# A change to a kernel

A Trainium2 kernel in Tile. Each change is traced through the code before it is run; then its result is given, and at the end why.

## The inputs

From the reference program:

~~~python
D_MODEL = 1024
BATCH = 1
SEQ = 1024
DEPTH = 1
MIX_WIDTH = D_MODEL
ATTN_WIDTH = MIX_WIDTH // 2
CONV_WIDTH = MIX_WIDTH - ATTN_WIDTH
DIFF_HEAD_DIM = 64
V_HEAD_DIM = 2 * DIFF_HEAD_DIM
N_ATTN_HEADS = ATTN_WIDTH // V_HEAD_DIM
CONV_KERNEL = 31
FFN_HIDDEN = ((-(-8 * D_MODEL // 3) + 255) // 256) * 256
PLE_DIM = 256
Q_BLOCK = 128
IN_COLS = 3 * ATTN_WIDTH + 2 * CONV_WIDTH
EPS = 1e-6
kernel_name = "hybrid_diffattn_conformer_conv_block"
_drawn_inputs = setup_inputs
def setup_inputs(seed: int = 0) -> dict:
    key = jax.random.key(seed)
    ks = jax.random.split(key, 24)
    f32 = jnp.float32
    def nrm(k, shape, scale):
        return jax.random.normal(k, shape, f32) * scale
    def gain(k, shape):
        return 1.0 + 0.05 * jax.random.normal(k, shape, f32)
    L = DEPTH
    return {
        "x": nrm(ks[0], (BATCH, SEQ, D_MODEL), 1.0),
        "p": nrm(ks[1], (DEPTH, BATCH, SEQ, PLE_DIM), 1.0),
        "attn_norm": gain(ks[2], (L, D_MODEL)),
        "w_in": nrm(ks[3], (L, D_MODEL, IN_COLS), D_MODEL ** -0.5),
        "q_norm": gain(ks[4], (L, DIFF_HEAD_DIM)),
        "k_norm": gain(ks[5], (L, DIFF_HEAD_DIM)),
        "lambda_q1": nrm(ks[6], (L, DIFF_HEAD_DIM), 0.1),
        "lambda_k1": nrm(ks[7], (L, DIFF_HEAD_DIM), 0.1),
        "lambda_q2": nrm(ks[8], (L, DIFF_HEAD_DIM), 0.1),
        "lambda_k2": nrm(ks[9], (L, DIFF_HEAD_DIM), 0.1),
        "head_norm": gain(ks[10], (L, V_HEAD_DIM)),
        "conv_w": nrm(ks[11], (L, CONV_KERNEL, CONV_WIDTH), CONV_KERNEL ** -0.5),
        "conv_b": nrm(ks[12], (L, CONV_WIDTH), 0.02),
        "conv_ln_g": gain(ks[13], (L, CONV_WIDTH)),
        "conv_ln_b": nrm(ks[14], (L, CONV_WIDTH), 0.02),
        "w_out": nrm(ks[15], (L, MIX_WIDTH, D_MODEL), MIX_WIDTH ** -0.5),
        "ffn_norm": gain(ks[16], (L, D_MODEL)),
        "w_gate": nrm(ks[17], (L, D_MODEL, FFN_HIDDEN), D_MODEL ** -0.5),
        "w_up": nrm(ks[18], (L, D_MODEL, FFN_HIDDEN), D_MODEL ** -0.5),
        "w_down": nrm(ks[19], (L, FFN_HIDDEN, D_MODEL), FFN_HIDDEN ** -0.5),
        "ple_norm": gain(ks[20], (L, D_MODEL)),
        "w_ple_gate": nrm(ks[21], (L, D_MODEL, D_MODEL), D_MODEL ** -0.5),
        "w_ple_proj": nrm(ks[22], (L, PLE_DIM, D_MODEL), PLE_DIM ** -0.5),
    }
def setup_inputs(seed=0):
    import zlib
    import numpy as np
    out = dict(_drawn_inputs(seed))
    spreads = {}
    factors = {'lambda_q1': 184.04,
     'lambda_k2': 200.0,
     'conv_b': 4.334,
     'conv_ln_g': 2.72,
     'conv_ln_b': 7.948,
     'ple_norm': 26.15,
     'q_norm': 4.344,
     'k_norm': 3.82,
     'head_norm': 2.886,
     'lambda_k1': 8.0,
     'ffn_norm': 2.883}
    for name, (base, spread) in spreads.items():
        noise = np.random.default_rng([zlib.crc32(name.encode()), seed]).standard_normal(out[name].shape)
        drawn = base * np.exp(spread * noise) if base else spread * noise
        out[name] = __import__('jax').numpy.asarray(drawn.astype(out[name].dtype))
    for name, factor in factors.items():
        out[name] = (out[name] * factor).astype(out[name].dtype)
    return out
~~~

## The kernel

This version passes the check below.

~~~python
import math
from contextlib import ExitStack, contextmanager
import concourse.bass as bass
import concourse.tile as tile
from concourse import mybir
from concourse._compat import with_exitstack
F32 = mybir.dt.float32
F32R = mybir.dt.float32r
BF16 = mybir.dt.bfloat16
AF = mybir.ActivationFunctionType
ALU = mybir.AluOpType
AX = mybir.AxisListType
PSUM = bass.MemoryType.PSUM
DRAM = bass.MemoryType.DRAM
P = 128
S = 1024
D = 1024
NT = S // P
KT = D // P
HID = 2816
NHID = HID // P
NH = 4
HD = 64
CW = 512
NCT = CW // P
TAPS = 31
PAD = TAPS // 2
PLE = 256
EPS = 1e-6
LAM_INIT = 0.8 - 0.6 * math.exp(-0.3 * 0)
VSCALE = 2.0 ** -10
SLOPES = [2.0 ** (-8.0 * (h + 1) / NH) for h in range(NH)]
NB = 16
CDELAY = 400
LNDELAY = 0
ND0 = 22
ND3 = 18
OTB = 4
@with_exitstack
def hybrid_block(ctx: ExitStack, tc: tile.TileContext, I, out):
    nc = tc.nc
    dma = nc.sync.dma_start
    const = ctx.enter_context(tc.tile_pool(name="const", bufs=1))
    dram = ctx.enter_context(tc.tile_pool(name="dram", bufs=1, space=DRAM))
    def f32(ap):
        return ap.bitcast(F32)
    def psum_pool(name):
        return tc.tile_pool(name=name, bufs=1, space=PSUM, reuse_waits="tile")
    def sb_pool(name, side=None):
        return tc.tile_pool(name=name, bufs=1, side=side, reuse_waits="tile")
    def split(h, l, src, eng_h=None, eng_l=None):
        if eng_h is None:
            nc.scalar.copy(h, src)
        else:
            eng_h.tensor_copy(h, src)
        (eng_l or nc.vector).tensor_sub(l, src, f32(h))
    def mm3(ps, lh, ll, rh, rl, first, last):
        nc.tensor.matmul(ps, lh, rh, start=first, stop=False)
        nc.tensor.matmul(ps, lh, rl, start=False, stop=False)
        nc.tensor.matmul(ps, ll, rh, start=False, stop=last)
    @contextmanager
    def later(n):
        keep = tc.cur_priority
        tc.cur_priority = keep + n
        yield
        tc.cur_priority = keep
    qh_d = [dram.tile([NH * P, 512], F32R, name=f"qh_d{c}") for c in range(2)]
    ql_d = [dram.tile([NH * P, 512], F32R, name=f"ql_d{c}") for c in range(2)]
    kh_d = dram.tile([NH * P, S], F32R, name="kh_d")
    kl_d = dram.tile([NH * P, S], F32R, name="kl_d")
    vh_d = dram.tile([S, CW], F32R, name="vh_d")
    vl_d = dram.tile([S, CW], F32R, name="vl_d")
    bias_d = dram.tile([(NH + 1) * NB, S], F32R, name="bias_d")
    ident = const.tile([P, P], F32, name="ident")
    mhalf = const.tile([P, 4], F32, name="mhalf")
    nc.gpsimd.memset(mhalf, -0.5)
    def rstd_of(ss, scale, n, pool, name):
        ms = pool.tile([P, n], F32, name=name + "_ms", tag="st_ms", bufs=4)
        nc.gpsimd.tensor_scalar(ms, ss, scale, EPS, ALU.mult, ALU.add)
        r = pool.tile([P, n], F32, name=name + "_r", tag="st_r", bufs=4)
        nc.gpsimd.tensor_tensor(r, ms, mhalf[:, 0:1].broadcast_to([P, n]) if n > 4 else mhalf[:, :n], ALU.pow)
        return r
    def norm_transpose(xt, gain, t, hT, lT, pool, pp, name, xn):
        junk = pool.tile([P, D], BF16, name=name + "_junk", tag="njunk", bufs=1)
        ss = pool.tile([P, 1], F32, name=name + "_ss", tag="nss", bufs=3)
        nc.scalar.activation(junk, xt, AF.Square, accum_out=ss)
        r = rstd_of(ss, 1.0 / D, 1, pool, name)
        nc.vector.scalar_tensor_tensor(xn, xt, r, gain, ALU.mult, ALU.mult)
        half, tt = t // 4, t % 4
        for g in range(2):
            tp = pp.tile([P, 4, P], F32, name=f"{name}_tp{g}", tag="tp", bufs=2)
            for k in range(4):
                kt = 4 * g + k
                nc.tensor.transpose(tp[:, k, :], xn[:, kt * P:(kt + 1) * P], ident)
            ts_ = slice(tt * P, (tt + 1) * P)
            split(hT[half][g][:, :, ts_], lT[half][g][:, :, ts_], tp)
    def load_w(pool, raw_src, shape, name, nraw, nhl, eng_l=None):
        rawp, pool = pool
        raw = rawp.tile(shape, F32, name=name + "_raw", tag="raw", bufs=nraw)
        dma(raw, raw_src)
        h = pool.tile(shape, F32R, name=name + "_h", tag="whl", bufs=nhl)
        l = pool.tile(shape, F32R, name=name + "_l", tag="whl", bufs=nhl)
        split(h, l, raw, None, eng_l)
        return h, l
    def w_set(pool, src, c0, name, kt=KT, nraw=3, nhl=12, eng_l=None):
        res = {}
        def load(g):
            res[g] = load_w(pool, src[:, 2 * g:2 * g + 2, c0:c0 + 512], [P, 2, 512], f"{name}{g}", nraw, nhl, eng_l)
        def get(k):
            return res[k // 2][0][:, k % 2, :], res[k // 2][1][:, k % 2, :]
        return load, get
    right = ctx.enter_context(ExitStack())
    cvy = right.enter_context(sb_pool("cvy", side="right"))
    ps1 = psum_pool("ps1").__enter__()
    es1 = ExitStack()
    hp = es1.enter_context(sb_pool("hp"))
    p1m = es1.enter_context(sb_pool("p1m"))
    wp1 = es1.enter_context(sb_pool("wp1"))
    es1r = ExitStack()
    cv = es1r.enter_context(sb_pool("cv", side="right"))
    gain1 = p1m.tile([P, D], F32, name="gain1")
    hT = [[hp.tile([P, 4, 512], F32R, name=f"hT{i}{g}") for g in range(2)] for i in range(2)]
    lT = [[hp.tile([P, 4, 512], F32R, name=f"lT{i}{g}") for g in range(2)] for i in range(2)]
    x = I["x"][0]
    w_in = I["w_in"][0].rearrange("(k p) c -> p k c", p=P)
    def proj_tok(ps, t, ws):
        half, tt = t // 4, t % 4
        a = slice(tt * P, (tt + 1) * P)
        for k in range(KT):
            wh, wl = ws(k)
            mm3(ps, hT[half][k // 4][:, k % 4, a], lT[half][k // 4][:, k % 4, a], wh, wl, k == 0, k == KT - 1)
    wv_load, wv = w_set((wp1, wp1), w_in, 2 * CW, "wv", eng_l=nc.gpsimd)
    def v_tile(t):
        ps = ps1.tile([P, 512], F32, name=f"pv{t}", tag="mm", bufs=6)
        proj_tok(ps, t, wv)
        vh = p1m.tile([P, CW], F32R, name=f"vh{t}", tag="nat", bufs=6)
        vl = p1m.tile([P, CW], F32R, name=f"vl{t}", tag="nat", bufs=6)
        nc.scalar.activation(vh, ps, AF.Copy, scale=VSCALE)
        nc.vector.scalar_tensor_tensor(vl, ps, VSCALE, f32(vh), ALU.mult, ALU.subtract)
        dma(f32(vh_d[t * P:(t + 1) * P, :]), f32(vh))
        dma(f32(vl_d[t * P:(t + 1) * P, :]), f32(vl))
    for t in range(NT):
        xt = cvy.tile([P, D], F32, name=f"x{t}", tag="y", bufs=4)
        dma(xt, x[t * P:(t + 1) * P, :])
        if t == 0:
            dma(ident, I["c_ident"])
            dma(gain1, I["attn_norm"].to_broadcast([P, D]))
        if t < 4:
            wv_load(t)
        xn = cv.tile([P, D], F32, name=f"xn{t}", tag="pr", bufs=2)
        norm_transpose(xt, gain1, t, hT, lT, p1m, ps1, f"n1_{t}", xn)
        if t >= 3:
            for i in range(4) if t == 3 else (t,):
                v_tile(i)
    vec = cv.tile([16, P], F32, name="vec", tag="sg", bufs=2)
    dma(vec[0:4, :], I["conv_b"][0].rearrange("(j p) -> j p", p=P))
    dma(vec[4:8, :], I["conv_ln_g"][0].rearrange("(j p) -> j p", p=P))
    dma(vec[8:12, :], I["conv_ln_b"][0].rearrange("(j p) -> j p", p=P))
    dma(vec[12:13, :], I["head_norm"])
    for i, n in ((13, "q_norm"), (14, "k_norm")):
        for m in range(2):
            dma(vec[i:i + 1, m * HD:(m + 1) * HD], I[n])
    dma(vec[15:16, :], I["head_norm"])
    cwt = cv.tile([TAPS, CW], F32, name="cwt", tag="sg", bufs=2)
    dma(cwt, I["conv_w"][0])
    vtp = ps1.tile([P, 4, P], F32, name="vtp", tag="tp", bufs=2)
    nc.tensor.transpose(vtp[:, 0, 0:16], vec, ident[:16, :16])
    cols = const.tile([P, 16], F32, name="cols")
    nc.vector.tensor_copy(cols, vtp[:, 0, 0:16])
    ctp = ps1.tile([P, 4, P], F32, name="ctp", tag="tp", bufs=2)
    for j in range(NCT):
        nc.tensor.transpose(ctp[:, j, 0:TAPS], cwt[:, j * P:(j + 1) * P], ident[:TAPS, :TAPS])
    cw = cv.tile([P, NCT, TAPS], F32, name="cw")
    nc.vector.tensor_copy(cw, ctp[:, :, 0:TAPS])
    convb, lng, lnb, hng = cols[:, 0:4], cols[:, 4:8], cols[:, 8:12], cols[:, 12:13]
    qg = const.tile([P, 1], F32, name="qg")
    nc.vector.tensor_scalar_mul(qg, cols[:, 13:14], HD ** -0.5)
    kg = cols[:, 14:15]
    lamt = cv.tile([P, 4, HD], F32, name="lamt", tag="sg", bufs=2)
    for i, n in enumerate(("lambda_q1", "lambda_k1", "lambda_q2", "lambda_k2")):
        dma(lamt[:, i, :], I[n].to_broadcast([P, HD]))
    lamp = cv.tile([P, 2, HD], F32, name="lamp", tag="sg", bufs=2)
    for i in range(2):
        nc.vector.tensor_mul(lamp[:, i, :], lamt[:, 2 * i, :], lamt[:, 2 * i + 1, :])
    lams = const.tile([P, 2], F32, name="lams")
    nc.vector.tensor_reduce(lams, lamp, AX.X, ALU.add)
    lame = const.tile([P, 2], F32, name="lame")
    nc.scalar.activation(lame, lams, AF.Exp)
    neglam = const.tile([P, 1], F32, name="neglam")
    nc.vector.tensor_sub(neglam, lame[:, 1:2], lame[:, 0:1])
    nc.vector.tensor_scalar_add(neglam, neglam, -LAM_INIT)
    bt = cv.tile([(NH + 1) * NB, S], F32, name="bt", tag="pr", bufs=2)
    dma(bt, I["c_bias"])
    btr = cv.tile([(NH + 1) * NB, S], F32R, name="btr", tag="pr", bufs=2)
    nc.vector.tensor_copy(btr, bt)
    dma(f32(bias_d), f32(btr))
    dist = cv.tile([P, P], F32, name="dist", tag="sg", bufs=2)
    dma(dist, I["c_dist"])
    identb = const.tile([P, P], BF16, name="identb")
    nc.vector.tensor_copy(identb, ident)
    distb = const.tile([P, NH, P], BF16, name="distb")
    for h in range(NH):
        nc.vector.tensor_scalar_mul(distb[:, h, :], dist, -SLOPES[h])
    ys = []
    def conv_tile(j, ndve, delay):
        ca, cg = 3 * CW + j * P, 4 * CW + j * P
        wa = load_w((wp1, wp1), w_in[:, :, ca:ca + P], [P, KT, P], f"wa{j}", 3, 12, nc.gpsimd)
        wg = load_w((wp1, wp1), w_in[:, :, cg:cg + P], [P, KT, P], f"wg{j}", 3, 12, nc.gpsimd)
        u = cv.tile([P, S + 2 * PAD], F32, name=f"u{j}", tag="u", bufs=3)
        nc.gpsimd.memset(u[:, 0:PAD], 0.0)
        nc.gpsimd.memset(u[:, PAD + S:], 0.0)
        for half in range(2):
            pa = ps1.tile([P, 512], F32, name=f"pa{j}{half}", tag="mm", bufs=6)
            pg = ps1.tile([P, 512], F32, name=f"pg{j}{half}", tag="mm", bufs=6)
            for ps, (wh, wl) in ((pg, wg), (pa, wa)):
                for k in range(KT):
                    mm3(ps, wh[:, k, :], wl[:, k, :], hT[half][k // 4][:, k % 4, :], lT[half][k // 4][:, k % 4, :],
                        k == 0, k == KT - 1)
            sg = cv.tile([P, 512], F32, name=f"sg{j}{half}", tag="sg", bufs=2)
            nc.scalar.activation(sg, pg, AF.Sigmoid)
            nc.vector.tensor_mul(u[:, PAD + half * 512:PAD + (half + 1) * 512], pa, sg)
        y = cvy.tile([P, S], F32, name=f"y{j}", tag="y", bufs=4)
        ys.append(y)
        y2 = cv.tile([P, S], F32, name=f"z{j}", tag="z", bufs=1)
        with later(delay):
            nc.scalar.activation(y2, u[:, 0:S], AF.Identity, scale=cw[:, j, 0:1], bias=convb[:, j:j + 1])
            nd, np_ = list(range(1, ndve + 1)), list(range(ndve + 1, TAPS))
            k0 = nd[0]
            nc.vector.tensor_scalar_mul(y, u[:, k0:k0 + S], cw[:, j, k0:k0 + 1])
            for i in range(1, max(len(nd), len(np_) + 1)):
                if i < len(nd):
                    k = nd[i]
                    nc.vector.scalar_tensor_tensor(y, u[:, k:k + S], cw[:, j, k:k + 1], y, ALU.mult, ALU.add)
                if i <= len(np_):
                    k = np_[i - 1]
                    pr = cv.tile([P, S], F32, name=f"pr{j}_{k}", tag="pr", bufs=2)
                    nc.scalar.activation(pr, u[:, k:k + S], AF.Copy, scale=cw[:, j, k:k + 1])
                    nc.gpsimd.tensor_add(y2, y2, pr)
            nc.gpsimd.tensor_add(y, y, y2)
    def qk_proj(nm, c0, g, hd, ld):
        load, ws = w_set((wp1, wp1), w_in, c0, "w" + nm, eng_l=nc.vector)
        for i in range(4):
            load(i)
        for t in range(NT):
            ps = ps1.tile([P, 512], F32, name=f"p{nm}{t}", tag="mm", bufs=6)
            proj_tok(ps, t, ws)
            sq = p1m.tile([P, 512], F32, name=f"sq{nm}{t}", tag="sq", bufs=6)
            nc.scalar.activation(sq, ps, AF.Square)
            ss = p1m.tile([P, 8], F32, name=f"ss{nm}{t}", tag="qss", bufs=4)
            nc.vector.tensor_reduce(ss, sq.rearrange("p (a b) -> p a b", b=HD), AX.X, ALU.add)
            r = rstd_of(ss, 1.0 / HD, 8, p1m, f"r{nm}{t}")
            qn = p1m.tile([P, 8, HD], F32, name=f"n{nm}{t}", tag="sq", bufs=6)
            nc.vector.tensor_mul(qn, ps.rearrange("p (a b) -> p a b", b=HD), r.unsqueeze(2).broadcast_to([P, 8, HD]))
            tp = ps1.tile([P, 4, P], F32, name=f"t{nm}{t}", tag="tp", bufs=2)
            for h in range(NH):
                nc.tensor.transpose(tp[:, h, :], qn[:, 2 * h:2 * h + 2, :], ident)
            qh = p1m.tile([P, NH, P], F32R, name=f"{nm}h{t}", tag="nat", bufs=6)
            ql = p1m.tile([P, NH, P], F32R, name=f"{nm}l{t}", tag="nat", bufs=6)
            nc.scalar.activation(qh, tp, AF.Copy, scale=g)
            nc.vector.scalar_tensor_tensor(ql, tp, g, f32(qh), ALU.mult, ALU.subtract)
            for dst, src in ((hd, qh), (ld, ql)):
                c0 = t * P % dst[0].shape[1]
                dma(f32(dst[t // 4][:, c0:c0 + P]).rearrange("(h p) s -> p h s", p=P), f32(src))
    def conv_ln(tq):
        yns = []
        ynp = cv.tile([P, 2, CW], F32, name=f"yn{tq}", tag="pr", bufs=2)
        for t in (2 * tq, 2 * tq + 1):
            tp = ps1.tile([P, 4, P], F32, name=f"ytp{t}", tag="mm", bufs=6)
            for j in range(NCT):
                nc.tensor.transpose(tp[:, j, :], ys[j][:, t * P:(t + 1) * P], ident)
            yn = ynp[:, t % 2, :]
            nc.scalar.copy(yn, tp.rearrange("p a b -> p (a b)"))
            st = p1m.tile([P, 6], F32, name=f"yst{t}", tag="yst", bufs=2)
            nc.vector.bn_stats(st, yn)
            mv = p1m.tile([P, 2], F32, name=f"ymv{t}", tag="ymv", bufs=2)
            nc.vector.bn_aggr(mv, st)
            r = rstd_of(mv[:, 1:2], 1.0, 1, p1m, f"yr{t}")
            nc.vector.tensor_scalar(yn, yn, mv[:, 0:1], r, ALU.subtract, ALU.mult)
            yns.append(yn)
        for jj in range(2):
            tp = ps1.tile([P, 2, 2 * P], F32, name=f"ytb{tq}{jj}", tag="mm", bufs=6)
            for j2 in range(2):
                j = 2 * jj + j2
                for tt in range(2):
                    nc.tensor.transpose(tp[:, j2, tt * P:(tt + 1) * P], yns[tt][:, j * P:(j + 1) * P], ident)
            cs = slice(2 * tq * P, (2 * tq + 2) * P)
            for j2 in range(2):
                j = 2 * jj + j2
                nc.scalar.activation(ys[j][:, cs], tp[:, j2, :], AF.Identity, scale=lng[:, j:j + 1], bias=lnb[:, j:j + 1])
    conv_tile(0, ND0, CDELAY)
    conv_tile(1, ND0, CDELAY)
    conv_tile(2, ND0, CDELAY)
    conv_tile(3, ND3, CDELAY)
    qk_proj("k", CW, kg, [kh_d, kh_d], [kl_d, kl_d])
    qk_proj("q", 0, qg, qh_d, ql_d)
    with later(LNDELAY):
        for tq in range(4):
            conv_ln(tq)
    es1.close()
    es1r.close()
    ps1.release()
    mixes = ExitStack()
    mcp = mixes.enter_context(sb_pool("mcp", side="right"))
    map_ = mixes.enter_context(sb_pool("map"))
    ps2 = psum_pool("ps2").__enter__()
    es2 = ExitStack()
    wtp = es2.enter_context(sb_pool("wtp"))
    a2 = es2.enter_context(sb_pool("a2"))
    ep = es2.enter_context(sb_pool("ep"))
    hk, hv, qp = [None, None], [None, None], [None, None]
    hv[1] = es2.enter_context(sb_pool("hv1"))
    qp[0] = es2.enter_context(sb_pool("qp0"))
    hk[1] = es2.enter_context(sb_pool("hk1"))
    hk[0] = es2.enter_context(sb_pool("hk0"))
    hv[0] = es2.enter_context(sb_pool("hv0"))
    qp[1] = es2.enter_context(sb_pool("qp1"))
    def act_set(pool, name):
        r = [[None, None], [None, None]]
        for i in range(2):
            for w in range(2):
                r[w][i] = pool.tile([P, 4, 512], F32R, name=f"{name}{'hl'[w]}{i}", tag="act", bufs=4)
        return r
    mA = act_set(map_, "mA")
    mC = act_set(mcp, "mC")
    def conv_silu():
        for half in range(2):
            cs = slice(half * 512, (half + 1) * 512)
            for j in range(NCT):
                sl = a2.tile([P, 512], F32, name=f"ysl{half}{j}", tag="ot", bufs=OTB)
                nc.scalar.activation(sl, ys[j][:, cs], AF.Silu)
                split(mC[0][half][:, j, :], mC[1][half][:, j, :], sl, nc.vector, nc.gpsimd)
    for h in range(NH):
        ka = hk[h % 2].tile([P, 2, S], F32R, name=f"ka{h}", tag="ka")
        kb = hk[h % 2].tile([HD + NB, 2, S], F32R, name=f"kb{h}", tag="kb")
        khs = f32(kh_d[h * P:(h + 1) * P, :]).rearrange("(m d) s -> d m s", m=2)
        kls = f32(kl_d[h * P:(h + 1) * P, :]).rearrange("(m d) s -> d m s", m=2)
        dma(f32(ka[0:HD]), khs)
        dma(f32(ka[HD:P]), kls)
        dma(f32(kb[0:HD]), khs)
        for m in range(2):
            dma(f32(kb[HD:HD + NB, m, :]), f32(bias_d[NH * NB:(NH + 1) * NB, :]))
        vh = hv[h % 2].tile([P, NT, P], F32R, name=f"avh{h}", tag="avh")
        vl = hv[h % 2].tile([P, NT, P], F32R, name=f"avl{h}", tag="avl")
        for c in range(2):
            cs = slice(c * 512, (c + 1) * 512)
            qa = qp[c].tile([P, 2, 512], F32R, name=f"qa{h}{c}", tag="qa")
            qb = qp[c].tile([HD + NB, 2, 512], F32R, name=f"qb{h}{c}", tag="qb")
            qhs = f32(qh_d[c][h * P:(h + 1) * P, :]).rearrange("(m d) s -> d m s", m=2)
            qls = f32(ql_d[c][h * P:(h + 1) * P, :]).rearrange("(m d) s -> d m s", m=2)
            dma(f32(qa[0:HD]), qhs)
            dma(f32(qa[HD:P]), qhs)
            dma(f32(qb[0:HD]), qls)
            for m in range(2):
                dma(f32(qb[HD:HD + NB, m, :]), f32(bias_d[h * NB:(h + 1) * NB, cs]))
            if c == 0:
                for dst, src in ((vh, vh_d), (vl, vl_d)):
                    dma(f32(dst), f32(src[:, h * P:(h + 1) * P]).rearrange("(t p) e -> p t e", p=P))
            r0 = a2.tile([P, 4], F32, name=f"r0{h}{c}", tag="r0", bufs=2)
            av = ps2.tile([P, 512], F32, name=f"av{h}{c}", tag="av", bufs=1)
            for pr_ in range(2):
                wth = wtp.tile([P, NT, 2 * P], F32R, name=f"wth{h}{c}{pr_}", tag="wth", bufs=2)
                wtl = wtp.tile([P, NT, 2 * P], F32R, name=f"wtl{h}{c}{pr_}", tag="wtl", bufs=2)
                for ti in range(2):
                    tt = 2 * pr_ + ti
                    t = 4 * c + tt
                    ts_ = slice(tt * P, (tt + 1) * P)
                    es, sums = [], []
                    for m in range(2):
                        sp = ps2.tile([P, S], F32, name=f"s{h}{t}{m}", tag="S", bufs=2)
                        for kc in range(2):
                            o = sp[:, kc * 512:(kc + 1) * 512]
                            diag = t // 4 == kc
                            nc.tensor.matmul(o, qa[:, m, ts_], ka[:, m, kc * 512:(kc + 1) * 512], start=True, stop=False)
                            nc.tensor.matmul(o, qb[:, m, ts_], kb[:, m, kc * 512:(kc + 1) * 512], start=False, stop=not diag)
                            if diag:
                                nc.tensor.matmul(sp[:, t * P:(t + 1) * P], identb, distb[:, h, :], start=False, stop=True)
                        nm = a2.tile([P, 1], F32, name=f"nm{h}{t}{m}", tag="nm", bufs=6)
                        nc.vector.tensor_reduce(nm, sp, AX.X, ALU.max, negate=True)
                        e = ep.tile([P, S], F32, name=f"e{h}{t}{m}", tag=f"e{m}", bufs=3 - m)
                        s = a2.tile([P, 1], F32, name=f"sm{h}{t}{m}", tag="sm", bufs=8)
                        nc.scalar.activation(e, sp, AF.Exp, bias=nm, accum_out=s)
                        es.append(e)
                        sums.append(s)
                    nc.vector.reciprocal(r0[:, tt:tt + 1], sums[0])
                    rs1 = a2.tile([P, 1], F32, name=f"rs{h}{t}", tag="rs", bufs=4)
                    nc.vector.reciprocal(rs1, sums[1])
                    cf = a2.tile([P, 1], F32, name=f"cf{h}{t}", tag="cf", bufs=4)
                    nc.vector.tensor_scalar(cf, sums[0], rs1, neglam, ALU.mult, ALU.mult)
                    nc.gpsimd.tensor_scalar(es[1], es[1], cf, 1.0, ALU.mult, ALU.mult)
                    nc.gpsimd.tensor_add(es[0], es[0], es[1])
                    for g in range(2):
                        tp = ps2.tile([P, 4, P], F32, name=f"wt{h}{t}{g}", tag="tp", bufs=2)
                        for k in range(4):
                            kt = 4 * g + k
                            nc.tensor.transpose(tp[:, k, :], es[0][:, kt * P:(kt + 1) * P], ident)
                        a = slice(ti * P, (ti + 1) * P)
                        split(wth[:, 4 * g:4 * g + 4, a], wtl[:, 4 * g:4 * g + 4, a], tp)
                o = av[:, pr_ * 2 * P:(pr_ + 1) * 2 * P]
                for kt in range(NT):
                    mm3(o, vh[:, kt, :], vl[:, kt, :], wth[:, kt, :], wtl[:, kt, :], kt == 0, kt == NT - 1)
            c1 = a2.tile([P, 4], F32, name=f"c1{h}{c}", tag="c1", bufs=2)
            nc.vector.tensor_scalar_mul(c1, r0, 1.0 / VSCALE)
            c2 = a2.tile([P, 4], F32, name=f"c2{h}{c}", tag="c2", bufs=2)
            nc.vector.scalar_tensor_tensor(c2, c1, 1.0 / P, c1, ALU.mult, ALU.mult)
            ot = a2.tile([P, 512], F32, name=f"ot{h}{c}", tag="ot", bufs=OTB)
            nc.scalar.copy(ot, av)
            hn = ps2.tile([P, 4, P], F32, name=f"hn{h}{c}", tag="hn", bufs=1)
            for tt in range(4):
                nc.tensor.transpose(hn[:, tt, :], ot[:, tt * P:(tt + 1) * P], ident)
            on = a2.tile([P, 4, P], F32, name=f"on{h}{c}", tag="ot", bufs=OTB)
            nc.scalar.copy(on, hn)
            ss = a2.tile([P, 4], F32, name=f"hss{h}{c}", tag="hss", bufs=2)
            for tt in range(4):
                junk = a2.tile([P, P], BF16, name=f"hj{h}{c}{tt}", tag="hj", bufs=1)
                nc.scalar.activation(junk, on[:, tt, :], AF.Square, accum_out=ss[:, tt:tt + 1])
            nc.vector.tensor_mul(ss, ss, c2)
            nc.vector.tensor_scalar_add(ss, ss, EPS)
            sc = a2.tile([P, 4], F32, name=f"hsc{h}{c}", tag="hsc", bufs=2)
            nc.gpsimd.tensor_tensor(sc, ss, mhalf, ALU.pow)
            nc.vector.scalar_tensor_tensor(sc, sc, 1.0 - LAM_INIT, c1, ALU.mult, ALU.mult)
            nc.vector.tensor_mul(on, on, sc.unsqueeze(2).broadcast_to([P, 4, P]))
            hb = ps2.tile([P, 4, P], F32, name=f"hb{h}{c}", tag="hn", bufs=1)
            for tt in range(4):
                nc.tensor.transpose(hb[:, tt, :], on[:, tt, :], ident)
            hbf = hb.rearrange("p a b -> p (a b)")
            nc.scalar.activation(mA[0][c][:, h, :], hbf, AF.Copy, scale=hng)
            nc.vector.scalar_tensor_tensor(mA[1][c][:, h, :], hbf, hng, f32(mA[0][c][:, h, :]), ALU.mult, ALU.subtract)
    conv_silu()
    es2.close()
    ps2.release()
    ps3 = psum_pool("ps3").__enter__()
    es3 = ExitStack()
    wp = es3.enter_context(sb_pool("wp", side="right"))
    t5 = es3.enter_context(sb_pool("t5", side="right"))
    rawp = es3.enter_context(sb_pool("rawp", side="right"))
    sp3 = es3.enter_context(sb_pool("sp3", side="right"))
    xp = es3.enter_context(sb_pool("xp", side="right"))
    NHL = 11
    def kmaj(a, b):
        return lambda w, half, k: (a if k < 4 else b)[w][half][:, k % 4, :]
    def norm_set(name):
        a, b = act_set(map_, name + "a"), act_set(mcp, name + "b")
        hT = [[a[0][i], b[0][i]] for i in range(2)]
        lT = [[a[1][i], b[1][i]] for i in range(2)]
        return hT, lT, kmaj(a, b)
    x1 = xp.tile([P, NT, D], F32, name="x1")
    w_out = I["w_out"][0].rearrange("(k p) c -> p k c", p=P)
    gain2 = sp3.tile([P, D], F32, name="gain2", tag="gain", bufs=1)
    dma(gain2, I["ffn_norm"].to_broadcast([P, D]))
    mT = kmaj(mA, mC)
    h2 = None
    korder = [4, 5, 6, 7, 0, 1, 2, 3]
    for ch in range(2):
        cs = slice(ch * 512, (ch + 1) * 512)
        load, ws = w_set((rawp, wp), w_out, ch * 512, f"wo{ch}", nraw=2, nhl=NHL)
        for g in (2, 3, 0, 1):
            load(g)
        for t in range(NT):
            half, tt = t // 4, t % 4
            a = slice(tt * P, (tt + 1) * P)
            xt = t5.tile([P, 512], F32, name=f"xr{ch}{t}", tag="t512", bufs=4)
            dma(xt, x[t * P:(t + 1) * P, cs])
            ps = ps3.tile([P, 512], F32, name=f"po{ch}{t}", tag="mm", bufs=6)
            for i, k in enumerate(korder):
                wh, wl = ws(k)
                mm3(ps, mT(0, half, k)[:, a], mT(1, half, k)[:, a], wh, wl, i == 0, i == KT - 1)
            nc.vector.tensor_add(x1[:, t, cs], ps, xt)
            if ch == 1:
                if h2 is None:
                    h2T, l2T, h2 = norm_set("h2")
                xn = sp3.tile([P, D], F32, name=f"n2_{t}_xn", tag="xin", bufs=2)
                norm_transpose(x1[:, t, :], gain2, t, h2T, l2T, sp3, ps3, f"n2_{t}", xn)
    es4 = ExitStack()
    gp = es4.enter_context(sb_pool("gp"))
    wgs = I["w_gate"][0].rearrange("(k p) c -> p k c", p=P)
    wus = I["w_up"][0].rearrange("(k p) c -> p k c", p=P)
    wds = I["w_down"][0]
    for grp in range(NHID // 2):
        gts = []
        for i in range(2):
            f = 2 * grp + i
            fs = slice(f * P, (f + 1) * P)
            wg = load_w((rawp, wp), wgs[:, :, fs], [P, KT, P], f"fg{f}", 2, NHL)
            wu = load_w((rawp, wp), wus[:, :, fs], [P, KT, P], f"fu{f}", 2, NHL)
            gh = gp.tile([P, S], F32R, name=f"gh{f}", tag="gh", bufs=4)
            gl = cvy.tile([P, S], F32R, name=f"gl{f}", tag="y", bufs=4)
            for half in range(2):
                hs = slice(half * 512, (half + 1) * 512)
                pg = ps3.tile([P, 512], F32, name=f"fpg{f}{half}", tag="mm", bufs=6)
                pu = ps3.tile([P, 512], F32, name=f"fpu{f}{half}", tag="mm", bufs=6)
                for ps, (wh, wl) in ((pg, wg), (pu, wu)):
                    for k in range(KT):
                        mm3(ps, wh[:, k, :], wl[:, k, :], h2(0, half, k), h2(1, half, k), k == 0, k == KT - 1)
                sg = t5.tile([P, 512], F32, name=f"fsg{f}{half}", tag="t512", bufs=4)
                nc.scalar.activation(sg, pg, AF.Silu)
                gm = t5.tile([P, 512], F32, name=f"fgm{f}{half}", tag="t512", bufs=4)
                nc.vector.tensor_mul(gm, pu, sg)
                split(gh[:, hs], gl[:, hs], gm)
            gts.append((gh, gl))
        wd = []
        for i in range(2):
            f = 2 * grp + i
            wd.append(load_w((rawp, wp), wds[f * P:(f + 1) * P, :], [P, D], f"fd{f}", 2, NHL))
        for t in range(NT):
            for ch in range(2):
                cs = slice(ch * 512, (ch + 1) * 512)
                ps = ps3.tile([P, 512], F32, name=f"fd{grp}{t}{ch}", tag="mm", bufs=6)
                for i in range(2):
                    a = slice(t * P, (t + 1) * P)
                    mm3(ps, gts[i][0][:, a], gts[i][1][:, a], wd[i][0][:, cs], wd[i][1][:, cs], i == 0, i == 1)
                nc.vector.tensor_add(x1[:, t, cs], x1[:, t, cs], ps)
    es4.close()
    pl = mixes.enter_context(sb_pool("pl"))
    pin = pl.tile([P, NT, PLE], F32, name="pin")
    dma(pin, I["p"][0, 0].rearrange("(t p) c -> p t c", p=P))
    pTh = [cvy.tile([P, S], F32R, name=f"pTh{c}", tag="y", bufs=4) for c in range(2)]
    pTl = [cvy.tile([P, S], F32R, name=f"pTl{c}", tag="y", bufs=4) for c in range(2)]
    for c in range(2):
        for half in range(2):
            tp = ps3.tile([P, 4, P], F32, name=f"ptp{c}{half}", tag="tp", bufs=2)
            for tt in range(4):
                nc.tensor.transpose(tp[:, tt, :], pin[:, 4 * half + tt, c * P:(c + 1) * P], ident)
            hs = slice(half * 512, (half + 1) * 512)
            split(pTh[c][:, hs], pTl[c][:, hs], tp.rearrange("p a b -> p (a b)"))
    gain3 = sp3.tile([P, D], F32, name="gain3", tag="gain", bufs=1)
    dma(gain3, I["ple_norm"].to_broadcast([P, D]))
    h3T, l3T, h3 = norm_set("h3")
    for t in range(NT):
        xn = sp3.tile([P, D], F32, name=f"n3_{t}_xn", tag="xin", bufs=2)
        norm_transpose(x1[:, t, :], gain3, t, h3T, l3T, sp3, ps3, f"n3_{t}", xn)
    wpg = I["w_ple_gate"][0].rearrange("(k p) c -> p k c", p=P)
    wpp = I["w_ple_proj"][0].rearrange("(k p) c -> p k c", p=P)
    for ch in range(2):
        cs = slice(ch * 512, (ch + 1) * 512)
        pload, wpj = w_set((rawp, wp), wpp, ch * 512, f"wpp{ch}", kt=2, nraw=2, nhl=NHL)
        gload, ws = w_set((rawp, wp), wpg, ch * 512, f"wpg{ch}", nraw=2, nhl=NHL)
        pload(0)
        for g in range(4):
            gload(g)
        for t in range(NT):
            half, tt = t // 4, t % 4
            a = slice(tt * P, (tt + 1) * P)
            pj = ps3.tile([P, 512], F32, name=f"pj{ch}{t}", tag="mm", bufs=6)
            for k in range(2):
                wh, wl = wpj(k)
                mm3(pj, pTh[k][:, t * P:(t + 1) * P], pTl[k][:, t * P:(t + 1) * P], wh, wl, k == 0, k == 1)
            ps = ps3.tile([P, 512], F32, name=f"pgt{ch}{t}", tag="mm", bufs=6)
            for k in range(KT):
                wh, wl = ws(k)
                mm3(ps, h3(0, half, k)[:, a], h3(1, half, k)[:, a], wh, wl, k == 0, k == KT - 1)
            sg = t5.tile([P, 512], F32, name=f"psg{ch}{t}", tag="t512", bufs=4)
            nc.scalar.activation(sg, ps, AF.Sigmoid)
            o = t5.tile([P, 512], F32, name=f"o{ch}{t}", tag="t512", bufs=4)
            nc.vector.tensor_mul(o, pj, sg)
            nc.vector.tensor_add(o, o, x1[:, t, cs])
            dma(out[t * P:(t + 1) * P, cs], o)
    es3.close()
    mixes.close()
    ps3.release()
_INS = ["x", "p", "attn_norm", "w_in", "q_norm", "k_norm", "lambda_q1", "lambda_k1", "lambda_q2", "lambda_k2",
        "head_norm", "conv_w", "conv_b", "conv_ln_g", "conv_ln_b", "w_out", "ffn_norm", "w_gate", "w_up",
        "w_down", "ple_norm", "w_ple_gate", "w_ple_proj"]
def _constants():
    import numpy as np
    i = np.arange(S)
    ti = i // P
    rows = np.zeros(((NH + 1) * NB, S), np.float32)
    for t in range(NT):
        sgn = np.sign(ti - t)
        for h in range(NH):
            rows[h * NB + t] = -SLOPES[h] * (i - P * t) * sgn
            rows[h * NB + NT + t] = SLOPES[h] * sgn
        rows[NH * NB + t] = ti == t
        rows[NH * NB + NT + t] = (i - P * t) * (ti == t)
    j = np.arange(P)
    dist = np.abs(j[:, None] - j[None, :]).astype(np.float32)
    return {"c_ident": np.eye(P, dtype=np.float32), "c_dist": dist, "c_bias": rows}
def kernel(**inputs):
    import numpy as np
    import concourse.bacc as bacc
    from concourse.bass_utils import run_bass_kernel_spmd
    nc = bacc.Bacc("TRN2", target_bir_lowering=False, num_devices=1)
    arrays, aps = {}, {}
    for name, a in [(n, np.ascontiguousarray(inputs[n])) for n in _INS] + list(_constants().items()):
        arrays["in_" + name] = a
        aps[name] = nc.dram_tensor("in_" + name, a.shape, mybir.dt.from_np(a.dtype), kind="ExternalInput").ap()
    out = nc.dram_tensor("out_x", (1, S, D), F32, kind="ExternalOutput").ap()
    with tile.TileContext(nc, schedule_with_timeline_sim=True) as tc:
        hybrid_block(tc, aps, out[0])
    r = run_bass_kernel_spmd(nc, [arrays], core_ids=[0])
    return r.results[0]["out_x"]
~~~

## The check

Each version is built for the chip and then run in the instruction-level simulator with its race detector on. The run must end, and the outputs must be finite and agree with the reference within bounds. A version can fail by a data race, a semaphore race, a deadlock, NaN or inf, wrong values, a read of memory that it has not written, or a refusal by the build. The simulator fills memory that was never written with NaN and refuses most reads of bytes that still belong to an earlier tile. Tile gives a tile its slot at its first write; tiles of one tag take their slots in the order in which the code first writes them, while other ready work may be reordered; a deadlock over slots is found when the kernel is built.

## Change 1, to the kernel above

~~~diff
--- before.py
+++ after.py
@@ -33,8 +33,9 @@
 NB = 16
 CDELAY = 400
 LNDELAY = 0
-ND0 = 22
-ND3 = 18
+NVF = 4
+ND0 = 21
+ND3 = 24
 OTB = 4
 @with_exitstack
 def hybrid_block(ctx: ExitStack, tc: tile.TileContext, I, out):
@@ -76,12 +77,12 @@
     nc.gpsimd.memset(mhalf, -0.5)
     def rstd_of(ss, scale, n, pool, name):
         ms = pool.tile([P, n], F32, name=name + "_ms", tag="st_ms", bufs=4)
-        nc.gpsimd.tensor_scalar(ms, ss, scale, EPS, ALU.mult, ALU.add)
+        nc.vector.tensor_scalar(ms, ss, scale, EPS, ALU.mult, ALU.add)
         r = pool.tile([P, n], F32, name=name + "_r", tag="st_r", bufs=4)
         nc.gpsimd.tensor_tensor(r, ms, mhalf[:, 0:1].broadcast_to([P, n]) if n > 4 else mhalf[:, :n], ALU.pow)
         return r
-    def norm_transpose(xt, gain, t, hT, lT, pool, pp, name, xn):
-        junk = pool.tile([P, D], BF16, name=name + "_junk", tag="njunk", bufs=1)
+    def norm_transpose(xt, gain, t, hT, lT, pool, pp, name, xn, jpool, jbufs):
+        junk = jpool.tile([P, D], BF16, name=name + "_junk", tag="t512", bufs=jbufs)
         ss = pool.tile([P, 1], F32, name=name + "_ss", tag="nss", bufs=3)
         nc.scalar.activation(junk, xt, AF.Square, accum_out=ss)
         r = rstd_of(ss, 1.0 / D, 1, pool, name)
@@ -94,18 +95,18 @@
                 nc.tensor.transpose(tp[:, k, :], xn[:, kt * P:(kt + 1) * P], ident)
             ts_ = slice(tt * P, (tt + 1) * P)
             split(hT[half][g][:, :, ts_], lT[half][g][:, :, ts_], tp)
-    def load_w(pool, raw_src, shape, name, nraw, nhl, eng_l=None):
-        rawp, pool = pool
+    def load_w(rawp, hlp, raw_src, shape, name, nraw, nhl, eng_l=None):
         raw = rawp.tile(shape, F32, name=name + "_raw", tag="raw", bufs=nraw)
         dma(raw, raw_src)
-        h = pool.tile(shape, F32R, name=name + "_h", tag="whl", bufs=nhl)
-        l = pool.tile(shape, F32R, name=name + "_l", tag="whl", bufs=nhl)
+        h = hlp.tile(shape, F32R, name=name + "_h", tag="whl", bufs=nhl)
+        l = hlp.tile(shape, F32R, name=name + "_l", tag="whl", bufs=nhl)
         split(h, l, raw, None, eng_l)
         return h, l
-    def w_set(pool, src, c0, name, kt=KT, nraw=3, nhl=12, eng_l=None):
+    def w_set(rawp, hlps, src, c0, name, nraw, eng_l=None):
         res = {}
         def load(g):
-            res[g] = load_w(pool, src[:, 2 * g:2 * g + 2, c0:c0 + 512], [P, 2, 512], f"{name}{g}", nraw, nhl, eng_l)
+            res[g] = load_w(rawp, hlps[g][0], src[:, 2 * g:2 * g + 2, c0:c0 + 512], [P, 2, 512], f"{name}{g}",
+                            nraw, hlps[g][1], eng_l)
         def get(k):
             return res[k // 2][0][:, k % 2, :], res[k // 2][1][:, k % 2, :]
         return load, get
@@ -115,10 +116,15 @@
     es1 = ExitStack()
     hp = es1.enter_context(sb_pool("hp"))
     p1m = es1.enter_context(sb_pool("p1m"))
-    wp1 = es1.enter_context(sb_pool("wp1"))
+    wq = [None] * 6
+    wq[0] = es1.enter_context(sb_pool("wq0"))
+    p1g = es1.enter_context(sb_pool("p1g"))
+    rp1 = es1.enter_context(sb_pool("rp1"))
+    for i in (2, 3, 1, 4, 5):
+        wq[i] = es1.enter_context(sb_pool(f"wq{i}"))
     es1r = ExitStack()
     cv = es1r.enter_context(sb_pool("cv", side="right"))
-    gain1 = p1m.tile([P, D], F32, name="gain1")
+    gain1 = p1g.tile([P, D], F32, name="gain1")
     hT = [[hp.tile([P, 4, 512], F32R, name=f"hT{i}{g}") for g in range(2)] for i in range(2)]
     lT = [[hp.tile([P, 4, 512], F32R, name=f"lT{i}{g}") for g in range(2)] for i in range(2)]
     x = I["x"][0]
@@ -129,7 +135,7 @@
         for k in range(KT):
             wh, wl = ws(k)
             mm3(ps, hT[half][k // 4][:, k % 4, a], lT[half][k // 4][:, k % 4, a], wh, wl, k == 0, k == KT - 1)
-    wv_load, wv = w_set((wp1, wp1), w_in, 2 * CW, "wv", eng_l=nc.gpsimd)
+    wv_load, wv = w_set(rp1, [(wq[i], 2) for i in (0, 1, 2, 3)], w_in, 2 * CW, "wv", 3, nc.gpsimd)
     def v_tile(t):
         ps = ps1.tile([P, 512], F32, name=f"pv{t}", tag="mm", bufs=6)
         proj_tok(ps, t, wv)
@@ -148,10 +154,9 @@
         if t < 4:
             wv_load(t)
         xn = cv.tile([P, D], F32, name=f"xn{t}", tag="pr", bufs=2)
-        norm_transpose(xt, gain1, t, hT, lT, p1m, ps1, f"n1_{t}", xn)
-        if t >= 3:
-            for i in range(4) if t == 3 else (t,):
-                v_tile(i)
+        norm_transpose(xt, gain1, t, hT, lT, p1m, ps1, f"n1_{t}", xn, p1g, 1)
+        if t >= NT - NVF:
+            v_tile(t - (NT - NVF))
     vec = cv.tile([16, P], F32, name="vec", tag="sg", bufs=2)
     dma(vec[0:4, :], I["conv_b"][0].rearrange("(j p) -> j p", p=P))
     dma(vec[4:8, :], I["conv_ln_g"][0].rearrange("(j p) -> j p", p=P))
@@ -204,8 +209,8 @@
     ys = []
     def conv_tile(j, ndve, delay):
         ca, cg = 3 * CW + j * P, 4 * CW + j * P
-        wa = load_w((wp1, wp1), w_in[:, :, ca:ca + P], [P, KT, P], f"wa{j}", 3, 12, nc.gpsimd)
-        wg = load_w((wp1, wp1), w_in[:, :, cg:cg + P], [P, KT, P], f"wg{j}", 3, 12, nc.gpsimd)
+        wa = load_w(rp1, wq[(4, 0, 2, 4)[j]], w_in[:, :, ca:ca + P], [P, KT, P], f"wa{j}", 3, 2, nc.gpsimd)
+        wg = load_w(rp1, wq[(5, 1, 3, 5)[j]], w_in[:, :, cg:cg + P], [P, KT, P], f"wg{j}", 3, 2, nc.gpsimd)
         u = cv.tile([P, S + 2 * PAD], F32, name=f"u{j}", tag="u", bufs=3)
         nc.gpsimd.memset(u[:, 0:PAD], 0.0)
         nc.gpsimd.memset(u[:, PAD + S:], 0.0)
@@ -237,19 +242,19 @@
                     nc.scalar.activation(pr, u[:, k:k + S], AF.Copy, scale=cw[:, j, k:k + 1])
                     nc.gpsimd.tensor_add(y2, y2, pr)
             nc.gpsimd.tensor_add(y, y, y2)
-    def qk_proj(nm, c0, g, hd, ld):
-        load, ws = w_set((wp1, wp1), w_in, c0, "w" + nm, eng_l=nc.vector)
+    def qk_proj(nm, c0, g, hd, ld, slots):
+        load, ws = w_set(rp1, [(wq[i], 2) for i in slots], w_in, c0, "w" + nm, 3, nc.vector)
         for i in range(4):
             load(i)
         for t in range(NT):
             ps = ps1.tile([P, 512], F32, name=f"p{nm}{t}", tag="mm", bufs=6)
             proj_tok(ps, t, ws)
-            sq = p1m.tile([P, 512], F32, name=f"sq{nm}{t}", tag="sq", bufs=6)
+            sq = p1m.tile([P, 512], F32, name=f"sq{nm}{t}", tag="sq", bufs=8)
             nc.scalar.activation(sq, ps, AF.Square)
             ss = p1m.tile([P, 8], F32, name=f"ss{nm}{t}", tag="qss", bufs=4)
             nc.vector.tensor_reduce(ss, sq.rearrange("p (a b) -> p a b", b=HD), AX.X, ALU.add)
             r = rstd_of(ss, 1.0 / HD, 8, p1m, f"r{nm}{t}")
-            qn = p1m.tile([P, 8, HD], F32, name=f"n{nm}{t}", tag="sq", bufs=6)
+            qn = p1m.tile([P, 8, HD], F32, name=f"n{nm}{t}", tag="sq", bufs=8)
             nc.vector.tensor_mul(qn, ps.rearrange("p (a b) -> p a b", b=HD), r.unsqueeze(2).broadcast_to([P, 8, HD]))
             tp = ps1.tile([P, 4, P], F32, name=f"t{nm}{t}", tag="tp", bufs=2)
             for h in range(NH):
@@ -288,11 +293,13 @@
                 j = 2 * jj + j2
                 nc.scalar.activation(ys[j][:, cs], tp[:, j2, :], AF.Identity, scale=lng[:, j:j + 1], bias=lnb[:, j:j + 1])
     conv_tile(0, ND0, CDELAY)
+    for t in range(NVF, NT):
+        v_tile(t)
     conv_tile(1, ND0, CDELAY)
     conv_tile(2, ND0, CDELAY)
     conv_tile(3, ND3, CDELAY)
-    qk_proj("k", CW, kg, [kh_d, kh_d], [kl_d, kl_d])
-    qk_proj("q", 0, qg, qh_d, ql_d)
+    qk_proj("k", CW, kg, [kh_d, kh_d], [kl_d, kl_d], (0, 1, 2, 3))
+    qk_proj("q", 0, qg, qh_d, ql_d, (4, 5, 0, 1))
     with later(LNDELAY):
         for tq in range(4):
             conv_ln(tq)
@@ -309,10 +316,10 @@
     ep = es2.enter_context(sb_pool("ep"))
     hk, hv, qp = [None, None], [None, None], [None, None]
     hv[1] = es2.enter_context(sb_pool("hv1"))
+    hk[0] = es2.enter_context(sb_pool("hk0"))
+    hv[0] = es2.enter_context(sb_pool("hv0"))
     qp[0] = es2.enter_context(sb_pool("qp0"))
     hk[1] = es2.enter_context(sb_pool("hk1"))
-    hk[0] = es2.enter_context(sb_pool("hk0"))
-    hv[0] = es2.enter_context(sb_pool("hv0"))
     qp[1] = es2.enter_context(sb_pool("qp1"))
     def act_set(pool, name):
         r = [[None, None], [None, None]]
@@ -430,12 +437,12 @@
     ps2.release()
     ps3 = psum_pool("ps3").__enter__()
     es3 = ExitStack()
-    wp = es3.enter_context(sb_pool("wp", side="right"))
+    w8 = es3.enter_context(sb_pool("w8", side="right"))
+    rawp = es3.enter_context(sb_pool("rawp", side="right"))
     t5 = es3.enter_context(sb_pool("t5", side="right"))
-    rawp = es3.enter_context(sb_pool("rawp", side="right"))
+    w4 = es3.enter_context(sb_pool("w4", side="right"))
     sp3 = es3.enter_context(sb_pool("sp3", side="right"))
     xp = es3.enter_context(sb_pool("xp", side="right"))
-    NHL = 11
     def kmaj(a, b):
         return lambda w, half, k: (a if k < 4 else b)[w][half][:, k % 4, :]
     def norm_set(name):
@@ -452,7 +459,8 @@
     korder = [4, 5, 6, 7, 0, 1, 2, 3]
     for ch in range(2):
         cs = slice(ch * 512, (ch + 1) * 512)
-        load, ws = w_set((rawp, wp), w_out, ch * 512, f"wo{ch}", nraw=2, nhl=NHL)
+        wpl = [(w8, 8)] * 4 if ch == 0 else [(w8, 8), (w8, 8), (w4, 4), (w4, 4)]
+        load, ws = w_set(rawp, wpl, w_out, ch * 512, f"wo{ch}", 2)
         for g in (2, 3, 0, 1):
             load(g)
         for t in range(NT):
@@ -469,7 +477,7 @@
                 if h2 is None:
                     h2T, l2T, h2 = norm_set("h2")
                 xn = sp3.tile([P, D], F32, name=f"n2_{t}_xn", tag="xin", bufs=2)
-                norm_transpose(x1[:, t, :], gain2, t, h2T, l2T, sp3, ps3, f"n2_{t}", xn)
+                norm_transpose(x1[:, t, :], gain2, t, h2T, l2T, sp3, ps3, f"n2_{t}", xn, t5, 4)
     es4 = ExitStack()
     gp = es4.enter_context(sb_pool("gp"))
     wgs = I["w_gate"][0].rearrange("(k p) c -> p k c", p=P)
@@ -480,8 +488,8 @@
         for i in range(2):
             f = 2 * grp + i
             fs = slice(f * P, (f + 1) * P)
-            wg = load_w((rawp, wp), wgs[:, :, fs], [P, KT, P], f"fg{f}", 2, NHL)
-            wu = load_w((rawp, wp), wus[:, :, fs], [P, KT, P], f"fu{f}", 2, NHL)
+            wg = load_w(rawp, w8, wgs[:, :, fs], [P, KT, P], f"fg{f}", 2, 8)
+            wu = load_w(rawp, w8, wus[:, :, fs], [P, KT, P], f"fu{f}", 2, 8)
             gh = gp.tile([P, S], F32R, name=f"gh{f}", tag="gh", bufs=4)
             gl = cvy.tile([P, S], F32R, name=f"gl{f}", tag="y", bufs=4)
             for half in range(2):
@@ -500,7 +508,7 @@
         wd = []
         for i in range(2):
             f = 2 * grp + i
-            wd.append(load_w((rawp, wp), wds[f * P:(f + 1) * P, :], [P, D], f"fd{f}", 2, NHL))
+            wd.append(load_w(rawp, w4, wds[f * P:(f + 1) * P, :], [P, D], f"fd{f}", 2, 4))
         for t in range(NT):
             for ch in range(2):
                 cs = slice(ch * 512, (ch + 1) * 512)
@@ -527,13 +535,14 @@
     h3T, l3T, h3 = norm_set("h3")
     for t in range(NT):
         xn = sp3.tile([P, D], F32, name=f"n3_{t}_xn", tag="xin", bufs=2)
-        norm_transpose(x1[:, t, :], gain3, t, h3T, l3T, sp3, ps3, f"n3_{t}", xn)
+        norm_transpose(x1[:, t, :], gain3, t, h3T, l3T, sp3, ps3, f"n3_{t}", xn, t5, 4)
     wpg = I["w_ple_gate"][0].rearrange("(k p) c -> p k c", p=P)
     wpp = I["w_ple_proj"][0].rearrange("(k p) c -> p k c", p=P)
     for ch in range(2):
         cs = slice(ch * 512, (ch + 1) * 512)
-        pload, wpj = w_set((rawp, wp), wpp, ch * 512, f"wpp{ch}", kt=2, nraw=2, nhl=NHL)
-        gload, ws = w_set((rawp, wp), wpg, ch * 512, f"wpg{ch}", nraw=2, nhl=NHL)
+        pload, wpj = w_set(rawp, [(pl, 2)], wpp, ch * 512, f"wpp{ch}", 2)
+        wpl = [(w8, 8)] * 4 if ch == 0 else [(w4, 4), (w4, 4), (w8, 8), (w8, 8)]
+        gload, ws = w_set(rawp, wpl, wpg, ch * 512, f"wpg{ch}", 2)
         pload(0)
         for g in range(4):
             gload(g)
~~~

### Trace

1. The hunks, in order.
- Constants: `NVF = 4`, `ND0` 22 to 21, `ND3` 18 to 24.
- `rstd_of`: the `ms` instruction moves from GpSimd to VectorE.
- `norm_transpose`: `junk` comes from `jpool`, tag "t512", `bufs=jbufs`.
- `load_w`, `w_set`: separate raw pool, and a (pool, bufs) pair per weight group, tag "whl".
- Phase 1 pools: `wp1` becomes `wq[0..5]`, `rp1` and `p1g`; `gain1` moves to `p1g`.
- `wv` groups 0 to 3 go to `wq[0..3]`, bufs 2.
- First loop: `v_tile(0..3)` at t = 4..7.
- `conv_tile`: `wa` in `wq[(4,0,2,4)[j]]`, `wg` in `wq[(5,1,3,5)[j]]`.
- `qk_proj`: a `slots` argument; tag "sq" bufs 6 to 8.
- `v_tile(4..7)` moves behind `conv_tile(0)`; k uses wq 0,1,2,3 and q uses 4,5,0,1.
- Phase 2 pools reordered.
- Phase 3: `wp` (11 slots) becomes `w8` (8) and `w4` (4); `wpp` goes to `pl`, bufs 2; junk goes to `t5`.

2. `nc.vector.tensor_scalar(ms, ss, scale, EPS, ...)`: `ss` is `nss`, `qss` or `mv[:, 1:2]`, all fp32 SBUF, with immediate scalars. This is legal on VectorE. Its neighbours are `tensor_reduce` or `bn_aggr` before it and the GpSimd `pow` after it, each a tile dependency that Tile guards with a semaphore.

3. Taps. With ndve = 21, `nd` = 1..21 and `np_` = 22..30 (9 entries); the loop is `range(1, 21)`, so `nd[1..20]` and `np_[0..8]` are all visited. With ndve = 24, `nd` has 24 entries and `np_` = 25..30; `range(1, 24)` covers both. Tap 0 is the `y2` activation and `nd[0]` the first multiply. All 31 taps are summed.

4. Junk. In `p1g` the tag "t512" has only bufs 1. In `t5` it is passed 4, matching the other "t512" tiles. Its size is 1024 × 2 = 2048 bytes, the same as [P, 512] fp32. It is written once and never read. At ch = 1, `xr` is released by the `tensor_add` into `x1`, which the junk write follows, so the ring of 4 cannot block.

5. Phase 1 weight slots. Each `wq[i]` has two 4 KiB slots, one h/l pair. The order per pool, with the last reader of the previous tenant:
- wq0: wv0, wa1, wk0, wq2. wq1: wv1, wg1, wk1, wq3.
- wq2: wv2, wa2, wk2. wq3: wv3, wg2, wk3.
- wq4: wa0, wa3, wq0. wq5: wg0, wg3, wq1.

Does a tenant still have readers written after its successor? `wv` is last read by `v_tile(7)`, which stands before `conv_tile(1)`. `conv_tile(0)` runs while `wv` is live but uses wq4 and wq5, which are empty. k's four groups use four distinct pools, after conv 1 and 2. q's groups in wq0 and wq1 follow the last k matmul. Tag "raw" has 3 slots, each released by its split, and the splits only need earlier code. No weight cycle forms.

6. The moved `v_tile` calls. At t = 4..7 the index is 0, 1, 2, 3; `wv_load(0..3)` ran at t < 4, so `res` is complete, and `hT[0]` was written at t = 0..3. `range(4, 8)` covers the rest and reads `hT[1]`, written at t = 4..7. All eight row blocks of `vh_d` and `vl_d` are written before phase 2.

Can the later position close a cycle through tags "mm" or "nat"? The "mm" order is pv0..3, pa/pg of conv 0, pv4..7. `pg` is released by the sigmoid and `pa` by the multiply into `u0`, which takes a free "u" slot. Tag "sg" predecessors (`lamp`, `dist`) are released by setup instructions that touch no `wq` pool. "nat" tiles are released by their DMAs. The delayed taps of conv 0 depend on `u0`, `cw` and the "y", "z", "pr" slots, none held by a `v_tile`. That suspicion ends there.

7. Phase 1 space, KiB per partition. `hp` 8 × 8 = 64; weights 6 × 8 = 48 plus raw 12, as before; `cvy` 16; `gain1` 4; junk 2; "nat" 12; "sq" 16 (was 12); `cv`: "pr" 8, "sg" 4, "u" 3 × 4216 bytes = 12.4, "z" 4, `cw` 0.5; `const` about 2; small statistic tiles about 1. The sum is near 206. The Trainium skill, page "SBUF — State Buffer", gives about 208 KiB usable, so bytes are needed: 65536 + 49152 + 12288 + 16384 + 4096 + 2048 + 12288 + 16384 = 178176. `cv`: 8192 + 4096 + 3 × 4224 + 4096 + 512 = 29568, giving 207744. `const`: 512 + 256 + 1024 + 64 + five tiles padded to 32 bytes (160) = 2016, giving 209760. Statistics: ms 128, r 128, nss 96, qss 128, yst 64, ymv 64 = 608, giving 210368. The limit is about 208 KiB, leaving about 2.4 KiB.

8. Phase 3, `w_out`. ch = 0 loads four pairs into `w8`, all 8 slots. ch = 1 loads g = 2, 3 into `w4` (free) and g = 0, 1 into `w8`, taking wo0's first slots after the last ch = 0 matmul. With `nraw=2`, the raws of g = 0, 1 follow the splits into `w4`, which do not block.

9. FFN. Group 0: `fg0`, `fu0` take the four `w8` slots left by wo0; `fg1`, `fu1` take those of wo1 g = 0, 1 after the ch = 1 matmuls. Each pair is read only inside its own `f`. `wd` needs four `w4` slots per group, all released by the previous group's down matmuls (or wo1 for group 0). Group 10 behaves the same. Every slot dependency points at earlier code.

10. PLE. ch = 0: `wpp0` takes both `pl` slots and `wpg0` all 8 of `w8`. ch = 1: `wpp1` follows the last `pj0` matmul; g = 0, 1 use `w4`, g = 2, 3 use `w8` after ch = 0. While `wpp1`'s raw holds one raw slot, ch = 0 needs no further raw tile, so nothing circles. `wpp[:, 0:2, ...]` matches its two k rows.

11. Phase 3 space in bytes. Right: `cvy` 16384, `mcp` 32768, `w8` 32768, `rawp` 8192, `t5` 8192, `w4` 16384, `xp` 32768, `sp3` 4096 + 8192 + about 352 = 160096. Left: `const` 2016, `map` 32768, `gp` 16384 = 51168. Total 211264, under 212992; it grew by 4096 less the 2048 of "njunk". `pl` holds `pin` 8192 plus 8192, equal to the closed `gp`. Phase 2 only permutes pools of unchanged size.

12. Weighing. No fault follows from the printed lines. The riskiest new access is `wa1` and `wg1` taking wq0 and wq1 from `wv`; it is closed by `for t in range(NVF, NT): v_tile(t)` standing before `conv_tile(1, ...)`. The remaining risk is space, with margins of about 2.4 KiB and 1.5 KiB against an approximate limit. The forecast is a pass.

Verdict before the run: it passes the check (chance of passing: 80 in 100).

### Result

The version passed the check.

## Why change 1 passed

A near version was refused by the build:

~~~text
ValueError: Not enough space for pool "pl" with 24 kb per partition, max_allocated=0 in MemoryType.SB. There was 17.53125 kb per partition left
  Pool allocated at kernel.py:521
  line 598, in kernel: hybrid_block(tc, aps, out[0])
~~~

From that version to this one:

~~~diff
--- before.py
+++ after.py
@@ -541,5 +541,5 @@
     for ch in range(2):
         cs = slice(ch * 512, (ch + 1) * 512)
-        pload, wpj = w_set(rawp, [(pl, 4)], wpp, ch * 512, f"wpp{ch}", 2)
+        pload, wpj = w_set(rawp, [(pl, 2)], wpp, ch * 512, f"wpp{ch}", 2)
         wpl = [(w8, 8)] * 4 if ch == 0 else [(w4, 4), (w4, 4), (w8, 8), (w8, 8)]
         gload, ws = w_set(rawp, wpl, wpg, ch * 512, f"wpg{ch}", 2)
~~~

The change is most exposed on SBUF space in the last phase. The deciding line is `pload, wpj = w_set(rawp, [(pl, 2)], wpp, ch * 512, f"wpp{ch}", 2)`. A "whl" tile is [P, 2, 512] at 4 bytes, 4096 bytes per partition. Pool `pl` also holds `pin`, 8 × 256 × 4 = 8192 bytes. With bufs 2 the pool is 8192 + 2 × 4096 = 16384 bytes, the size of `gp` (4 × 4096), which `es4.close()` frees just before.

The near version passes `(pl, 4)`: 8192 + 4 × 4096 = 24576 bytes, the "24 kb per partition" of the message, against "17.53125 kb per partition left". The rule comes from that message: a pool must fit in what remains when it is allocated, or the build refuses the kernel. With 16 KiB, 1.53125 KiB (1568 bytes) stay free.

Two slots are enough by the code: each `ch` loads one h/l pair with `pload(0)`, and the pair of `wpp1` takes the slots after the last `pj` matmul of ch = 0, which is earlier code and needs no further "raw" tile. In phase 1, `v_tile(4..7)` stands before `conv_tile(1, ...)`, so `wv` has no reader left when `wa1` and `wg1` take `wq[0]` and `wq[1]`. A chip run is not run.

The trace in hindsight. Step 11 decided it: it summed phase 3 to 211264 bytes and set `pl` at 16384, equal to the closed `gp`; step 10 showed two `pl` slots cannot circle. Step 2 is wrong in one point: it names only `tensor_reduce` or `bn_aggr` as the producer of `ss`, but the "nss" tile of `norm_transpose` is written by the ScalarE `activation` through `accum_out=ss`. That is also a tile dependency, so the conclusion of the step stands. The sums 178176, 29568, 210368, 160096 and 51168 recount correctly. Steps 7 and 11 rested on an approximate limit of 212992 and on guessed padding of the small tiles. The message narrows the phase 3 doubt: 17.53125 KiB is 17952 bytes, so 1568 bytes remain after `pl`, 160 fewer than the 1728 that step 11 implies. The pass settles that phase 1 fits and that the build found no slot deadlock.

To carry over. When a change splits a shared weight pool into smaller pools or adds a tag to an existing pool, add up each phase per partition in bytes as bufs × tile size, and check that each reduced bufs still covers the tiles live at once.
